# A change to a kernel

A Trainium2 kernel in Tile. Each change is traced through the code before it is run; then its result is given, and at the end why.

## The inputs

From the reference program:

~~~python
D_MODEL = 1024
BATCH = 1
SEQ = 1024
DEPTH = 1
GRID_W = 64
CTX_LEN = 256
N_FOURIER_GROUPS = 4
FOURIER_GROUP_W = 128
FOURIER_W = N_FOURIER_GROUPS * FOURIER_GROUP_W
N_HEADS = 8
QK_NOPE = 64
QK_ROPE = 32
HEAD_QK = QK_NOPE + QK_ROPE
V_DIM = 64
Q_LORA = 256
KV_LORA = 128
MLA_W = N_HEADS * V_DIM
N_BRANCH = 2
D_FF = 4 * D_MODEL
D_IN = FOURIER_W + Q_LORA + KV_LORA + QK_ROPE + N_BRANCH * D_MODEL
ROPE_THETA = 10000.0
Q_BLOCK = 128
EPS = 1e-6
kernel_name = "hybrid_fourier_mla_dit_block"
_drawn_inputs = setup_inputs
def setup_inputs(seed: int = 0) -> dict:
    key = jax.random.key(seed)
    ks = jax.random.split(key, 24)
    D, L = D_MODEL, DEPTH
    def w(k, shape, fan_in, mult=1.0):
        return jax.random.normal(k, shape, jnp.float32) * (mult * fan_in ** -0.5)
    def gain(k, shape):
        return 1.0 + 0.05 * jax.random.normal(k, shape, jnp.float32)
    return {
        "x": jax.random.normal(ks[0], (BATCH, SEQ, D), jnp.float32),
        "c": jax.random.normal(ks[1], (BATCH, D), jnp.float32),
        "ctx": jax.random.normal(ks[2], (BATCH, CTX_LEN, D), jnp.float32),
        "c_ctx": jax.random.normal(ks[3], (D,), jnp.float32),
        "ada_w": w(ks[4], (L, D, 6 * D), D, 0.5),
        "ada_b": 0.02 * jax.random.normal(ks[5], (L, 6 * D), jnp.float32),
        "norm1_g": gain(ks[6], (L, D)),
        "norm2_g": gain(ks[7], (L, D)),
        "w_in": w(ks[8], (L, D, D_IN), D),
        "b_gate": 0.02 * jax.random.normal(ks[9], (L, N_BRANCH * D), jnp.float32),
        "w_fourier": w(ks[10], (L, FOURIER_W, D), FOURIER_W),
        "q_norm_g": gain(ks[11], (L, Q_LORA)),
        "w_qb": w(ks[12], (L, Q_LORA, N_HEADS * HEAD_QK), Q_LORA),
        "kv_norm_g": gain(ks[13], (L, KV_LORA)),
        "w_kvb": w(ks[14], (L, KV_LORA, N_HEADS * (QK_NOPE + V_DIM)), KV_LORA),
        "q_gain": gain(ks[15], (L, HEAD_QK)),
        "k_gain": gain(ks[16], (L, HEAD_QK)),
        "w_mla_o": w(ks[17], (L, MLA_W, D), MLA_W),
        "w_out": w(ks[18], (L, D, D), D),
        "w_up": w(ks[19], (L, D, D_FF), D),
        "w_down": w(ks[20], (L, D_FF, D), D_FF),
    }
def setup_inputs(seed=0):
    import zlib
    import numpy as np
    out = dict(_drawn_inputs(seed))
    spreads = {}
    factors = {'ctx': 8.0,
     'c_ctx': 6.662,
     'norm1_g': 7.972,
     'b_gate': 23.109,
     'q_norm_g': 8.0,
     'w_qb': 3.945,
     'kv_norm_g': 8.0,
     'q_gain': 8.0,
     'k_gain': 8.0,
     'norm2_g': 4.965}
    for name, (base, spread) in spreads.items():
        noise = np.random.default_rng([zlib.crc32(name.encode()), seed]).standard_normal(out[name].shape)
        drawn = base * np.exp(spread * noise) if base else spread * noise
        out[name] = __import__('jax').numpy.asarray(drawn.astype(out[name].dtype))
    for name, factor in factors.items():
        out[name] = (out[name] * factor).astype(out[name].dtype)
    return out
~~~

## The kernel

This version passes the check below.

~~~python
import math
from contextlib import ExitStack, nullcontext
import concourse.bass as bass
import concourse.tile as tile
from concourse import mybir
from concourse._compat import with_exitstack
from concourse.masks import make_identity
F32 = mybir.dt.float32
F32R = mybir.dt.float32r
F16 = mybir.dt.float16
BF16 = mybir.dt.bfloat16
I32 = mybir.dt.int32
AF = mybir.ActivationFunctionType
ALU = mybir.AluOpType
AX = mybir.AxisListType
P = 128
T = 1024
HF = 512
NC_ = 256
KB = 8
NH = 8
EPS = 1e-6
ADAB, N1G, N2G, BG, QNG, KVNG, QG, KG, KN = 0, 48, 56, 64, 80, 82, 83, 84, 85
LN_PS = 14.0 * math.log(2.0)
@with_exitstack
def hybrid_layer_kernel(ctx, tc, xT, ctxT, cvec, cctx, adaw, smalls, w_in4, w_in, w_qb, w_kvk, w_kvv, w_fo, w_f64,
                        w_mo, w_out, w_up, w_dn, tab, cch, sch, cpos, spos, alt, out):
    nc = tc.nc
    cst = ctx.enter_context(tc.tile_pool(name="cst", bufs=1))
    heap = ctx.enter_context(tc.tile_pool(name="heap", bufs=1))
    ps = ctx.enter_context(tc.tile_pool(name="ps", bufs=1, space=bass.MemoryType.PSUM))
    dp = ctx.enter_context(tc.tile_pool(name="dp", bufs=1, space=bass.MemoryType.DRAM))
    cnt = [0]
    def nm(s):
        cnt[0] += 1
        return f"{s}{cnt[0]}"
    def U(shape=(P, HF), dt=F32):
        return heap.tile(list(shape), dt, name=nm("u"), tag="u", bufs=58)
    def Tm(shape=(P, HF), dt=F32):
        return heap.tile(list(shape), dt, name=nm("t"), tag="t", bufs=8)
    def AB(shape, dt=F32):
        return heap.tile(list(shape), dt, name=nm("ab"), tag="ab", bufs=5)
    PB = {"p0": 2, "p1": 2, "p2": 2, "p4": 2}
    CYC = ["p0", "p1", "p2", "p4"]
    cyc = [0]
    def PS(tag=None, shape=(P, HF)):
        if tag is None:
            tag = CYC[cyc[0] % 4]
            cyc[0] += 1
        return ps.tile(list(shape), F32, name=nm("ps"), tag=tag, bufs=PB[tag])
    def D(shape, dt=F32):
        return dp.tile(list(shape), dt, name=nm("d"))
    def f32(ap):
        return ap.bitcast(F32)
    def mm(o, l, r, start, stop):
        return nc.tensor.matmul(o, lhsT=l, rhs=r, start=start, stop=stop)
    def mm3(o, trip, start=True, stop=True):
        n = len(trip)
        m0 = None
        for i, (lh, ll, rh, rl) in enumerate(trip):
            m = mm(o, lh, rh, start and i == 0, False)
            m0 = m0 or m
            mm(o, lh, rl, False, False)
            mm(o, ll, rh, False, stop and i == n - 1)
        return m0.ins
    def tt(o, a, b, op, eng=None):
        (eng or nc.vector).tensor_tensor(out=o, in0=a, in1=b, op=op)
    def stt(o, a, s, b, op0, op1):
        nc.vector.scalar_tensor_tensor(out=o, in0=a, scalar=s, in1=b, op0=op0, op1=op1)
    def act(o, i, f, **k):
        nc.scalar.activation(out=o, in_=i, func=f, **k)
    def split(src, h, l, eng=None):
        act(h, src, AF.Copy)
        tt(l, src, f32(h), ALU.subtract, eng)
    def wsplit(src, rows=P, cols=T, eng=None):
        raw = heap.tile([rows, cols], F32, name=nm("wr"), tag="wr", bufs=2)
        nc.sync.dma_start(out=raw, in_=src)
        h = heap.tile([rows, cols], F32R, name=nm("wh"), tag="wh", bufs=3)
        l = heap.tile([rows, cols], F32R, name=nm("wl"), tag="wl", bufs=3)
        split(raw, h, l, eng)
        return h, l
    def rchain(pin, inv, rows, n, mk):
        v = mk((rows, n))
        nc.vector.tensor_scalar(out=v, in0=pin, scalar1=inv, scalar2=EPS, op0=ALU.mult, op1=ALU.add)
        y = mk((rows, n))
        act(y, v, AF.Abs_reciprocal_sqrt)
        s = mk((rows, n))
        act(s, y, AF.Square)
        stt(v, v, -0.5, s, ALU.mult, ALU.mult)
        stt(s, v, 1.5, y, ALU.add, ALU.mult)
        return s
    sm = cst.tile([P, 86], F32, name="sm")
    nc.sync.dma_start(out=sm, in_=smalls)
    ones = cst.tile([P, P], F32, name="ones")
    nc.vector.memset(ones, 1.0)
    onesr = cst.tile([P, P], F32R, name="onesr")
    act(onesr, ones, AF.Copy)
    ident = cst.tile([P, P], F32, name="ident")
    make_identity(nc, ident)
    adam = cst.tile([P, 48], F32, name="adam")
    adac = cst.tile([P, 16], F32, name="adac")
    ax = cst.tile([P, 8], F32, name="ax")
    ac = cst.tile([P, 8], F32, name="ac")
    ax2 = cst.tile([P, 8], F32, name="ax2")
    g1h = cst.tile([P, 8], F32, name="g1h")
    bg2 = cst.tile([P, 16], F32, name="bg2")
    nc.vector.tensor_scalar_mul(out=bg2, in0=sm[:, BG:BG + 16], scalar1=0.5)
    qgs = cst.tile([P, 1], F32, name="qgs")
    nc.vector.tensor_scalar_mul(out=qgs, in0=sm[:, QG:QG + 1], scalar1=96.0 ** -0.5)
    lnps = cst.tile([P, 1], F32, name="lnps")
    nc.vector.memset(lnps, LN_PS)
    selq = cst.tile([P, 15], F32, name="selq")
    nc.vector.memset(selq, 0.0)
    nc.vector.memset(selq[:, 7:8], 1.0)
    selk = cst.tile([P, 14], F32, name="selk")
    nc.vector.memset(selk, 0.0)
    nc.vector.memset(selk[0:64, 6:7], 1.0)
    nc.vector.memset(selk[64:128, 7:8], 1.0)
    def ada(sil, blk, col, mk="wr"):
        bias = sm[:, ADAB + blk:ADAB + blk + 1]
        if mk == "u":
            for i in range(2):
                raw = U()
                nc.sync.dma_start(out=raw, in_=adaw[blk][:, i * HF:(i + 1) * HF])
                junk = Tm((P, HF), BF16)
                nc.vector.tensor_tensor_reduce(out=junk, in0=raw, in1=sil[i], scale=1.0,
                                               scalar=col if i else bias, op0=ALU.mult, op1=ALU.add, accum_out=col)
            return
        raw = AB((P, T)) if mk == "ab" else heap.tile([P, T], F32, name=nm("wr"), tag="wr", bufs=2)
        nc.sync.dma_start(out=raw, in_=adaw[blk])
        junk = Tm((P, T), BF16)
        nc.vector.tensor_tensor_reduce(out=junk, in0=raw, in1=sil, scale=1.0, scalar=bias,
                                       op0=ALU.mult, op1=ALU.add, accum_out=col)
    def stats_mm(o, sqs):
        for i, s in enumerate(sqs):
            mm(o, ones, s, i == 0, i == len(sqs) - 1)
    def modul(xk, a, R, b, h, l, n=HF, pool=False):
        t = Tm((P, n))
        stt(t, xk, a, R, ALU.mult, ALU.mult)
        if pool:
            act(t, t, AF.Identity, bias=b)
            split(t, h, l, nc.gpsimd)
            return
        act(h, t, AF.Identity, bias=b)
        stt(l, t, b, f32(h), ALU.add, ALU.subtract)
    gate_d = [[D([P, HF]) for _ in range(2)] for _ in range(16)]
    wq_d = [[D([96, HF]) for _ in range(2)] for _ in range(NH)]
    CN = [HF, HF, NC_]
    wk_d = [[D([P, CN[c]]) for c in range(3)] for _ in range(4)]
    kro_d = [D([32, CN[c]]) for c in range(3)]
    rq_d = [D([8, HF]) for _ in range(2)]
    rk_d = [D([8, CN[c]]) for c in range(3)]
    p_d = [D([P, 514]) for _ in range(2)] + [D([4, 514])]
    q_d = [D([P, HF]) for _ in range(2)]
    sil = heap.tile([P, T], F32, name="sil", tag="sil", bufs=1)
    nc.sync.dma_start(out=sil, in_=cvec.broadcast_to([P, T]))
    act(sil, sil, AF.Silu)
    silc = U(), U()
    hxh = [[None, None] for _ in range(KB)]
    hxl = [[None, None] for _ in range(KB)]
    def x_load(half, k):
        x = U()
        nc.sync.dma_start(out=x, in_=xT[k][:, half * HF:(half + 1) * HF])
        return x
    def x_sq(pst, x, j):
        sq = [Tm(), Tm()]
        for i in range(2):
            act(sq[i], x[i], AF.Square)
        tt(sq[0], sq[0], sq[1], ALU.add)
        mm(pst, ones, sq[0], j == 0, j == KB // 2 - 1)
    def hx_make(k, half, pool):
        h, l = U(dt=F32R), U(dt=F32R)
        modul(xs[half][k], ax[:, k:k + 1], R01[half], adam[:, k:k + 1], h, l, pool=pool)
        hxh[k][half], hxl[k][half] = h, l
    def ada1(k):
        ada(sil, 8 + k, adam[:, 8 + k:9 + k], "ab")
        stt(ax[:, k:k + 1], adam[:, 8 + k:9 + k], 1.0, sm[:, N1G + k:N1G + k + 1], ALU.add, ALU.mult)
        ada(sil, k, adam[:, k:k + 1], "ab")
    wk8 = []
    wpair = [None]
    def wk_load(k):
        raw = Tm()
        nc.sync.dma_start(out=raw, in_=w_in4[k])
        if k < 6:
            if k % 2 == 0:
                wpair[0] = (heap.tile([P, 2, HF], F32R, name=nm("wh"), tag="wh", bufs=3),
                            heap.tile([P, 2, HF], F32R, name=nm("wl"), tag="wl", bufs=3))
            h, l = wpair[0][0][:, k % 2], wpair[0][1][:, k % 2]
        else:
            h, l = U(dt=F32R), U(dt=F32R)
        split(raw, h, l, nc.gpsimd)
        wk8.append((h, l))
    xs, R01 = [[], []], []
    for half in range(2):
        pst = PS("p2")
        for j in range(KB // 2):
            xs[half] += [x_load(half, 2 * j), x_load(half, 2 * j + 1)]
            x_sq(pst, xs[half][2 * j:2 * j + 2], j)
            if j == 1 and half == 0:
                for i in range(2):
                    nc.sync.dma_start(out=silc[i], in_=cctx[:, i * HF:(i + 1) * HF].broadcast_to([P, HF]))
                    act(silc[i], silc[i], AF.Silu)
            if j == 3:
                ada1(half)
                wk_load(half)
        R01.append(rchain(pst, 1.0 / T, P, HF, U))
    acc4 = [[PS(t) for t in ("p0", "p1", "p2", "p4")] for _ in range(2)]
    for k in range(KB):
        if k + 2 < KB:
            ada1(k + 2)
            wk_load(k + 2)
        for half in range(2):
            hx_make(k, half, half == 0)
        for b in range(4):
            wh, wl = wk8[k]
            for half in range(2):
                mm3(acc4[half][b], [(wh[:, b * P:(b + 1) * P], wl[:, b * P:(b + 1) * P], hxh[k][half], hxl[k][half])],
                    k == 0, k == KB - 1)
    def wlist(w):
        return [w[0][:, k * P:(k + 1) * P] for k in range(KB)], [w[1][:, k * P:(k + 1) * P] for k in range(KB)]
    def blk_mm(o, w, ah, al):
        wh, wl = w if isinstance(w[0], list) else wlist(w)
        mm3(o, [(wh[k], wl[k], ah[k], al[k]) for k in range(len(ah))])
    hx_h = [[hxh[k][hf] for k in range(KB)] for hf in range(2)]
    hx_l = [[hxl[k][hf] for k in range(KB)] for hf in range(2)]
    kvl_h, kvl_l = [None] * 3, [None] * 3
    ql_h = [[None] * 2, [None] * 2]
    ql_l = [[None] * 2, [None] * 2]
    krsq = [None] * 3
    def copy_out(pt, n, mk):
        raw = mk((P, n))
        act(raw, pt[:, :n], AF.Copy)
        return raw
    def kv_evac(raw, c):
        n = CN[c]
        sq = Tm((P, n))
        act(sq, raw, AF.Square)
        pst = PS("p0")
        mm(pst[:, :n], ones, sq, True, True)
        R = rchain(pst[:, :n], 1.0 / P, P, n, Tm)
        stt(raw, raw, sm[:, KVNG:KVNG + 1], R, ALU.mult, ALU.mult)
        kvl_h[c], kvl_l[c] = U((P, n), F32R), U((P, n), F32R)
        split(raw, kvl_h[c], kvl_l[c])
    def kr_evac(pt, c):
        n = CN[c]
        sq = U((P, n))
        act(sq[64:96], pt[64:96, :n], AF.Square)
        krsq[c] = sq
        o = Tm((P, n))
        if c < 2:
            t2 = Tm((P, n))
            tb = Tm()
            nc.sync.dma_start(out=tb, in_=tab[:, c * HF:(c + 1) * HF])
            stt(o[64:96], pt[64:96, :n], sm[64:96, KG:KG + 1], tb[64:96], ALU.mult, ALU.mult)
            stt(t2[64:96], pt[96:128, :n], sm[96:128, KG:KG + 1], tb[96:128], ALU.mult, ALU.mult)
            tt(o[64:96], o[64:96], t2[64:96], ALU.add)
        else:
            nc.vector.tensor_scalar_mul(out=o[64:96], in0=pt[64:96, :n], scalar1=sm[64:96, KG:KG + 1])
        nc.sync.dma_start(out=kro_d[c], in_=o[64:96])
    def ql_evac(pts, c):
        raws, sqs = pts, []
        for raw in raws:
            sq = Tm()
            act(sq, raw, AF.Square)
            sqs.append(sq)
        pst = PS("p0")
        stats_mm(pst, sqs)
        R = rchain(pst, 1.0 / 256, P, HF, Tm)
        for i in range(2):
            stt(raws[i], raws[i], sm[:, QNG + i:QNG + i + 1], R, ALU.mult, ALU.mult)
            ql_h[c][i], ql_l[c][i] = U(dt=F32R), U(dt=F32R)
            split(raws[i], ql_h[c][i], ql_l[c][i])
    kvr = [copy_out(acc4[c][0], HF, U) for c in range(2)]
    for c in range(2):
        kr_evac(acc4[c][1], c)
    qlr = [[copy_out(p, HF, U) for p in acc4[c][2:4]] for c in range(2)]
    for c in range(2):
        kv_evac(kvr[c], c)
        ql_evac(qlr[c], c)
    ccht = cst.tile([P, 65], F32, name="ccht")
    nc.sync.dma_start(out=ccht, in_=cch)
    scht = cst.tile([P, 64], F32, name="scht")
    nc.sync.dma_start(out=scht, in_=sch)
    Ah, Al = AB((P, 4, 260), F32R), AB((P, 4, 260), F32R)
    Bh, Bl = AB((P, 4, 256), F32R), AB((P, 4, 256), F32R)
    a5 = U((1, 2, 260), F32R)
    gcyc = [0]
    def gtag():
        gcyc[0] += 1
        return ("p0", "p1")[gcyc[0] % 2]
    def f_group(g):
        w = wsplit(w_in[4 + g])
        pts = []
        for hf in (1, 0):
            p = PS(gtag())
            blk_mm(p, w, hx_h[hf], hx_l[hf])
            pts.append(p)
            if hf == 1:
                f1 = Tm()
                act(f1, p, AF.Copy)
        p0 = pts[1]
        fe, fo = Tm(), Tm()
        act(fe[:, 0:1], p0[:, 0:1], AF.Copy)
        nc.gpsimd.memset(fo[:, 0:1], 0.0)
        tt(fe[:, 1:], p0[:, 1:], f1[:, 1:], ALU.add)
        tt(fo[:, 1:], p0[:, 1:], f1[:, 1:], ALU.subtract)
        pa, pb = PS("p2"), PS("p2")
        pav = pa[:, 0:260].rearrange("p (n c) -> p n c", c=65)
        pbv = pb[:, 0:256].rearrange("p (n c) -> p n c", c=64)
        p5 = PS("p1")
        mm(p5[0:1, 0:65], f1[:, 0:1], ccht, True, True)
        for n in range(4):
            mm(pav[:, n], fe[:, n * P:(n + 1) * P], ccht, True, True)
            mm(pbv[:, n], fo[:, n * P:(n + 1) * P], scht, True, True)
        for o, i in ((Ah[:, :, g * 64:(g + 1) * 64], pav[:, :, 0:64]), (Ah[:, :, 256 + g:257 + g], pav[:, :, 64:65]),
                     (Bh[:, :, g * 64:(g + 1) * 64], pbv),
                     (a5[:, 0, g * 64:(g + 1) * 64], p5[0:1, 0:64]), (a5[:, 0, 256 + g:257 + g], p5[0:1, 64:65])):
            act(o, i, AF.Copy)
        for o, i, h in ((Al[:, :, g * 64:(g + 1) * 64], pav[:, :, 0:64], Ah[:, :, g * 64:(g + 1) * 64]),
                        (Al[:, :, 256 + g:257 + g], pav[:, :, 64:65], Ah[:, :, 256 + g:257 + g]),
                        (Bl[:, :, g * 64:(g + 1) * 64], pbv, Bh[:, :, g * 64:(g + 1) * 64]),
                        (a5[:, 1, g * 64:(g + 1) * 64], p5[0:1, 0:64], a5[:, 0, g * 64:(g + 1) * 64]),
                        (a5[:, 1, 256 + g:257 + g], p5[0:1, 64:65], a5[:, 0, 256 + g:257 + g])):
            tt(o, i, f32(h), ALU.subtract)
    def gate_run(ids):
        seq = [(i, hf) for i in ids[:-2] for hf in range(2)] + [(i, hf) for hf in range(2) for i in ids[-2:]]
        ws = {ids[0]: wlist(wsplit(w_in[8 + ids[0]]))}
        for n, (i, hf) in enumerate(seq):
            for j in seq[n + 1:n + 2] + seq[n + 2:n + 3] * (seq[n + 1:n + 2] != [] and seq[n + 1][1] == 1):
                if j[0] not in ws:
                    ws[j[0]] = wlist(wsplit(w_in[8 + j[0]]))
            w = ws[i]
            p = PS("p4")
            for k in range(KB):
                mm3(p, [(w[0][k], w[1][k], hx_h[hf][k], hx_l[hf][k])], k == 0, k == KB - 1)
                if k < KB - 1:
                    yield
            g = heap.tile([P, HF], F32, name=nm("g"), tag="g", bufs=1)
            act(g, p, AF.Tanh, scale=0.5, bias=bg2[:, i:i + 1])
            nc.sync.dma_start(out=gate_d[i][hf], in_=g)
            yield
    def gate(i, after=(None, None)):
        w = wsplit(w_in[8 + i])
        for hf in range(2):
            p = PS("p4")
            with (tc.issue_after(after[hf]) if after[hf] is not None else nullcontext()):
                blk_mm(p, w, hx_h[hf], hx_l[hf])
            g = heap.tile([P, HF], F32, name=nm("g"), tag="g", bufs=1)
            act(g, p, AF.Tanh, scale=0.5, bias=bg2[:, i:i + 1])
            nc.sync.dma_start(out=gate_d[i][hf], in_=g)
    def dft_c():
        th, tl = [], []
        for n in range(4):
            raw = Tm((P, 514))
            nc.sync.dma_start(out=raw, in_=cpos[n])
            h, l = U((P, 514), F32R), U((P, 514), F32R)
            split(raw, h, l)
            th.append(h)
            tl.append(l)
        raw = Tm((1, 514))
        nc.sync.dma_start(out=raw, in_=alt)
        ar = Tm((1, 514), F32R)
        act(ar, raw, AF.Copy)
        for m, (lo, hi) in enumerate(((0, 128), (128, 256), (256, 260))):
            M = hi - lo
            s = Tm((M, 514))
            for c0, c1 in ((0, 258), (258, 514)):
                p = PS("p2")
                o = p[0:M, 0:c1 - c0]
                mm3(o, [(Ah[:, n, lo:hi], Al[:, n, lo:hi], th[n][:, c0:c1], tl[n][:, c0:c1]) for n in range(4)],
                    True, False)
                mm(o, a5[:, 0, lo:hi], ar[:, c0:c1], False, False)
                mm(o, a5[:, 1, lo:hi], ar[:, c0:c1], False, True)
                act(s[:, c0:c1], o, AF.Copy)
            nc.sync.dma_start(out=p_d[m], in_=s)
    def dft_s():
        th, tl = [], []
        for n in range(4):
            raw = Tm()
            nc.sync.dma_start(out=raw, in_=spos[n])
            h, l = U((P, HF), F32R), U((P, HF), F32R)
            split(raw, h, l)
            th.append(h)
            tl.append(l)
        for m in range(2):
            p = PS("p2")
            mm3(p, [(Bh[:, n, m * P:(m + 1) * P], Bl[:, n, m * P:(m + 1) * P], th[n], tl[n]) for n in range(4)])
            s = Tm()
            act(s, p, AF.Copy)
            nc.sync.dma_start(out=q_d[m], in_=s)
    def context():
        for k in range(KB):
            ada(silc, 8 + k, adac[:, 8 + k:9 + k], "u")
            stt(ac[:, k:k + 1], adac[:, 8 + k:9 + k], 1.0, sm[:, N1G + k:N1G + k + 1], ALU.add, ALU.mult)
            ada(silc, k, adac[:, k:k + 1], "u")
            yield
        cr = []
        pst = PS("p0")
        for j in range(4):
            c = U((P, 2, NC_))
            for i in range(2):
                nc.sync.dma_start(out=c[:, i], in_=ctxT[2 * j + i])
            cr.append(c)
            sq = Tm((P, 2, NC_))
            act(sq, c, AF.Square)
            for i in range(2):
                mm(pst[:, :NC_], ones, sq[:, i], j == 0 and i == 0, j == 3 and i == 1)
        R = rchain(pst[:, :NC_], 1.0 / T, P, NC_, Tm)
        yield
        hch, hcl = [], []
        for j in range(4):
            h, l = U((P, 2, NC_), F32R), U((P, 2, NC_), F32R)
            for i in range(2):
                k = 2 * j + i
                modul(cr[j][:, i], ac[:, k:k + 1], R, adac[:, k:k + 1], h[:, i], l[:, i], NC_)
                hch.append(h[:, i])
                hcl.append(l[:, i])
        for b, ev in ((0, kv_evac), (1, kr_evac)):
            w = wsplit(w_in[b])
            p = PS("p2")
            blk_mm(p[:, :NC_], w, hch, hcl)
            ev(copy_out(p, NC_, Tm) if ev is kv_evac else p, 2)
            yield
    VT = [None] * 5
    inv8 = cst.tile([P, 8], F32, name="inv8")
    def kv_prep():
        wv = Tm()
        nc.sync.dma_start(out=wv, in_=w_kvv)
        sq = Tm()
        act(sq, wv, AF.Square, scale=sm[:, KVNG:KVNG + 1])
        s8 = cst.tile([P, 8], F32, name="s8")
        nc.vector.tensor_reduce(out=s8, in_=sq.rearrange("p (h d) -> p h d", d=64), op=ALU.add, axis=AX.X)
        p8 = PS("p0")
        mm(p8[:, 0:8], ones, s8, True, True)
        nc.vector.tensor_scalar(out=s8, in0=p8[:, 0:8], scalar1=float(P), scalar2=1e-30, op0=ALU.mult, op1=ALU.max)
        act(s8, s8, AF.Sqrt)
        nc.vector.tensor_single_scalar(out=inv8.bitcast(I32), in_=s8.bitcast(I32), scalar=0x7F800000,
                                       op=ALU.bitwise_and)
        nc.vector.reciprocal(out=s8, in_=inv8)
        nc.vector.tensor_scalar_mul(out=s8, in0=s8, scalar1=2.0 ** 14)
        nc.vector.tensor_scalar_mul(out=inv8, in0=inv8, scalar1=2.0 ** -14)
        tt(wv.rearrange("p (h d) -> p h d", d=64), wv.rearrange("p (h d) -> p h d", d=64),
           s8.unsqueeze(2).broadcast_to([P, 8, 64]), ALU.mult)
        wvh, wvl = U(dt=F32R), U(dt=F32R)
        split(wv, wvh, wvl)
        wk = Tm()
        nc.sync.dma_start(out=wk, in_=w_kvk)
        wkh, wkl = U(dt=F32R), U(dt=F32R)
        split(wk, wkh, wkl)
        yield
        for j in range(5):
            VT[j] = AB((P, 2, 8, 129), F16)
            nc.gpsimd.memset(VT[j][:, :, :, 64:65], 1.0)
            for i in range(2):
                tb = 2 * j + i
                c, o = tb // 4, (tb % 4) * P
                p = PS("p2")
                mm3(p, [(kvl_h[c][:, o:o + P], kvl_l[c][:, o:o + P], wvh, wvl),])
                pv = p.rearrange("p (h d) -> p h d", d=64)
                act(VT[j][:, i, :, 0:64], pv, AF.Copy)
                tt(VT[j][:, i, :, 65:129], pv, VT[j][:, i, :, 0:64], ALU.subtract)
            yield
        for c in range(3):
            n = CN[c]
            pst = PS("p0")
            mm(pst[0:8, :n], ones[64:96, 0:8], krsq[c][64:96, :], True, False)
            for pr in range(4):
                p = PS("p2")
                mm3(p[:, :n], [(wkh[:, pr * P:(pr + 1) * P], wkl[:, pr * P:(pr + 1) * P], kvl_h[c], kvl_l[c])])
                sq = Tm((P, n))
                act(sq, p[:, :n], AF.Square)
                mm(pst[0:8, :n], selk[:, 6 - 2 * pr:14 - 2 * pr], sq, False, pr == 3)
                w = Tm((P, n))
                act(w, p[:, :n], AF.Copy, scale=sm[:, KN:KN + 1])
                nc.sync.dma_start(out=wk_d[pr][c], in_=w)
                if pr % 2 == 1:
                    yield
            r = rchain(pst[0:8, :n], 1.0 / 96, 8, n, Tm)
            nc.sync.dma_start(out=rk_d[c], in_=r)
    qmarks = []
    def q_prep():
        wqh, wql = [], []
        for i in range(4):
            raw = Tm()
            nc.sync.dma_start(out=raw, in_=w_qb[i])
            h, l = U(dt=F32R), U(dt=F32R)
            split(raw, h, l)
            wqh.append(h)
            wql.append(l)
        yield
        for c in range(2):
            pst = PS("p0")
            tb = Tm()
            nc.sync.dma_start(out=tb, in_=tab[:, c * HF:(c + 1) * HF])
            for h in range(NH):
                p = PS("p2")
                trip = []
                for kb in range(2):
                    o = (h % 2) * 256 + kb * P
                    trip.append((wqh[h // 2][:, o:o + P], wql[h // 2][:, o:o + P], ql_h[c][kb], ql_l[c][kb]))
                qmarks.append(mm3(p, trip))
                sq = Tm()
                act(sq[0:96], p[0:96], AF.Square)
                mm(pst[0:8], selq[0:96, 7 - h:15 - h], sq[0:96], h == 0, h == NH - 1)
                w = Tm()
                stt(w[0:96], p[0:96], qgs[0:96], tb[0:96], ALU.mult, ALU.mult)
                t2 = Tm()
                stt(t2[64:96], p[96:128], qgs[96:128], tb[96:128], ALU.mult, ALU.mult)
                tt(w[64:96], w[64:96], t2[64:96], ALU.add, nc.gpsimd)
                nc.sync.dma_start(out=wq_d[h][c], in_=w[0:96])
                yield
            r = rchain(pst[0:8], 1.0 / 96, 8, HF, Tm)
            nc.sync.dma_start(out=rq_d[c], in_=r)
            yield c
    def ada_rest(b0, b1):
        for blk in range(b0, b1):
            col = adam[:, blk:blk + 1]
            if blk % 3 == 0:
                pr = cst.tile([P, 2], F32, name="pr", bufs=2)
                for i in range(2):
                    raw = U()
                    nc.sync.dma_start(out=raw, in_=adaw[blk][:, i * HF:(i + 1) * HF])
                    tt(raw, raw, sil[:, i * HF:(i + 1) * HF], ALU.mult, nc.gpsimd)
                    act(raw, raw, AF.Copy, accum_out=pr[:, i:i + 1])
                stt(col, pr[:, 0:1], sm[:, ADAB + blk:ADAB + blk + 1], pr[:, 1:2], ALU.add, ALU.add)
            else:
                ada([sil[:, i * HF:(i + 1) * HF] for i in range(2)], blk, col, "u")
            yield
    cx = context()
    for g in range(4):
        f_group(g)
        next(cx)
        next(cx)
    for _ in cx:
        pass
    ag = ada_rest(16, 40)
    dft_c()
    for _ in range(4):
        next(ag)
    dft_s()
    for _ in kv_prep():
        next(ag, None)
    khs = [[U((97, CN[c]), F32R) for c in range(3)] for _ in range(2)]
    kls = [[U((108, 514), F32R) for c in range(3)] for _ in range(2)]
    for a in range(2):
        for c in range(3):
            for o in range(0, CN[c], P):
                act(khs[a][c][96:97, o:o + P], ones[96:97, :], AF.Copy)
    qhs = [[None, None] for _ in range(NH)]
    qls = [[None, None] for _ in range(NH)]
    nid = cst.tile([P, P], F32, name="nid")
    nc.vector.tensor_scalar_mul(out=nid, in0=ident, scalar1=-1.0)
    def khats(h):
        kh, kl = khs[h % 2], kls[h % 2]
        for c in range(3):
            n = CN[c]
            w = Tm((96, n))
            nc.sync.dma_start(out=w[0:64], in_=wk_d[h // 2][c][(h % 2) * 64:(h % 2) * 64 + 64, :])
            nc.sync.dma_start(out=w[64:96], in_=kro_d[c])
            r = Tm((96, n))
            nc.sync.dma_start(out=r, in_=rk_d[c][h:h + 1, :].broadcast_to([96, n]))
            tt(w, w, r, ALU.mult, nc.gpsimd)
            act(kh[c][0:96], w, AF.Copy)
            tt(kl[c][0:96, 0:n], w, f32(kh[c][0:96]), ALU.subtract)
            yield
    def qhats(h, c):
        w = Tm((96, HF))
        nc.sync.dma_start(out=w, in_=wq_d[h][c])
        r = Tm((96, HF))
        nc.sync.dma_start(out=r, in_=rq_d[c][h:h + 1, :].broadcast_to([96, HF]))
        tt(w, w, r, ALU.mult, nc.gpsimd)
        qhs[h][c] = U((97, HF), F32R)
        qls[h][c] = U((96, HF), F32R)
        act(qhs[h][c][0:96], w, AF.Copy)
        tt(qls[h][c], w, f32(qhs[h][c][0:96]), ALU.subtract)
        yield
    def smax(h, c):
        kh = khs[h % 2]
        mx = cst.tile([P, 4, 3], F32, name="mx", bufs=2)
        for qb in range(4):
            for kc in range(3):
                n = CN[kc]
                p = PS("p0")
                mm(p[:, :n], qhs[h][c][0:96, qb * P:(qb + 1) * P], kh[kc][0:96], True, True)
                nc.vector.reduce_max(out=mx[:, qb, kc:kc + 1], in_=p[:, :n], axis=AX.X)
                yield
        m4 = cst.tile([P, 4], F32, name="m4", bufs=2)
        nc.vector.reduce_max(out=m4, in_=mx, axis=AX.X)
        dg = Tm((P, 4, P), F32R)
        tt(dg, nid.unsqueeze(1).broadcast_to([P, 4, P]), m4.unsqueeze(2).broadcast_to([P, 4, P]), ALU.mult)
        yield
        yield
        p = PS("p0")
        mm(p, onesr, dg.rearrange("p a b -> p (a b)"), True, True)
        act(qhs[h][c][96:97, :], p[96:97, :], AF.Copy)
        yield
    FH = 6
    def prepared():
        for h in range(NH):
            for c in range(2):
                if c == 0:
                    yield from khats(h)
                yield from qhats(h, c)
                yield from smax(h, c)
            if h == FH:
                yield from fmap_prep()
    Ph, Pl, Qh, Ql = [], [], [], []
    def fmap_prep():
        for src, n, hs, ls in ((p_d[0], 514, Ph, Pl), (p_d[1], 514, Ph, Pl), (q_d[0], HF, Qh, Ql),
                               (q_d[1], HF, Qh, Ql)):
            raw = Tm((P, n))
            nc.sync.dma_start(out=raw, in_=src)
            h, l = U((P, n), F32R), U((P, n), F32R)
            split(raw, h, l)
            hs.append(h)
            ls.append(l)
            yield
    def stack(src, n, lo, o):
        raw, h, all_ = Tm((4, n)), Tm((4, n), F32R), Tm((108, n))
        nc.sync.dma_start(out=raw, in_=src)
        for i in range(3):
            if i != lo:
                nc.sync.dma_start(out=all_[96 + 4 * i:100 + 4 * i], in_=src)
        split(raw, h, raw)
        yield
        nc.sync.dma_start(out=all_[96 + 4 * lo:100 + 4 * lo], in_=raw)
        act(o[96:108, 0:n], all_[96:108], AF.Copy)
    P4 = kls[0][2]
    W4 = kls[0][0:2]
    def stacks():
        yield from stack(p_d[2], 514, 1, P4)
        yield
        for i in range(2):
            yield from stack(w_f64[:, i * HF:(i + 1) * HF], HF, 2, W4[i])
            yield
    att = [None, None]
    at_d = [[D([P, HF]) for _ in range(2)] for _ in range(4)]
    attTh = [[None, None] for _ in range(4)]
    attTl = [[None, None] for _ in range(4)]
    ei = [0]
    marks = []
    def score(h, c, kb):
        kh, kl = khs[h % 2], kls[h % 2]
        kc, o = kb // 4, (kb % 4) * P
        p = PS("p1")
        m = mm(p, kh[kc][0:97, o:o + P], qhs[h][c][0:97], True, False)
        if kb in (0, 5):
            marks.append(m.ins)
        mm(p, kh[kc][0:96, o:o + P], qls[h][c], False, False)
        mm(p, kl[kc][0:96, o:o + P], qhs[h][c][0:96], False, True)
        p32 = Tm()
        pp = heap.tile([P, 2, HF], F16, name=nm("pp"), tag="pp", bufs=5)
        i = ei[0]
        ei[0] += 1
        if i % 4:
            act(pp[:, 0], p, AF.Exp, bias=lnps)
        act(p32, p, AF.Exp, bias=lnps)
        if i % 4 == 0:
            nc.vector.tensor_copy(out=pp[:, 0], in_=p32)
        tt(pp[:, 1], p32, pp[:, 0], ALU.subtract, nc.vector if i % 3 == 0 else nc.gpsimd)
        return pp
    pvs = {}
    later = [None]
    def weigh(h, c, kb, pp, lo):
        if kb == 0 and not lo:
            pvs[h, c] = [PS("p2", (P, 2, 256)) for _ in range(2)]
        for qb in range(4):
            o_ = pvs[h, c][qb // 2][:, qb % 2]
            v = VT[kb // 2][:, kb % 2, h]
            if lo:
                mm(o_[:, 0:65], pp[:, 1, qb * P:(qb + 1) * P], v[:, 0:65], False, kb == 9 and qb % 2 == 1)
            else:
                mm(o_[:, 0:129], pp[:, 0, qb * P:(qb + 1) * P], v, kb == 0 and qb % 2 == 0, False)
        if not (lo and kb == 9):
            return
        pv = pvs.pop((h, c))
        if h % 2 == 0:
            att[c] = U((P, 4, P))
        for j in range(2):
            rs = cst.tile([P, 2, 1], F32, name="rs", bufs=2)
            nc.vector.reciprocal(out=rs, in_=pv[j][:, :, 64:65])
            nc.vector.tensor_scalar_mul(out=rs, in0=rs, scalar1=inv8[:, h:h + 1])
            o12 = Tm((P, 2, 2, 64))
            o1, o2 = o12[:, 0], o12[:, 1]
            tt(o2, pv[j][:, :, 65:129], rs.broadcast_to([P, 2, 64]), ALU.mult)
            tt(o1, pv[j][:, :, 0:64], rs.broadcast_to([P, 2, 64]), ALU.mult)
            tt(att[c][:, 2 * j:2 * j + 2, (h % 2) * 64:(h % 2) * 64 + 64], o1, o2, ALU.add,
               nc.vector if h == NH - 1 else nc.gpsimd)
        if h % 2 == 1:
            later[0] = (h // 2, c)
    def att_tr(cb, c):
        p = PS("p0")
        for qb in range(4):
            nc.tensor.transpose(out=p[:, qb * P:(qb + 1) * P], in_=att[c][:, qb, :], identity=ident)
        if cb == 3:
            attTh[cb][c], attTl[cb][c] = U(dt=F32R), U(dt=F32R)
            split(p, attTh[cb][c], attTl[cb][c])
            return
        o = Tm()
        nc.vector.tensor_copy(out=o, in_=p)
        nc.sync.dma_start(out=at_d[cb][c], in_=o)
    side = prepared()
    done = [0]
    def advance(n):
        while done[0] < n:
            done[0] += 1
            next(side, None)
    NB, NQ = 5, 4
    GS, GE = 0, 134
    c_ = 0
    st = stacks()
    for i, m in enumerate(q_prep()):
        if i % 2 == 1:
            next(st, None)
        if m == 0:
            c_ = i
        if i % 2 == 0:
            next(ag, None)
        if c_ and i > c_ + 1:
            advance((i - c_ - 1) * 2)
    advance(19)
    wf = [None] * 4
    def wf_load(dp_):
        raw = heap.tile([P, 2, 512], F32, name=nm("wr"), tag="wr", bufs=2)
        nc.sync.dma_start(out=raw, in_=w_fo[dp_].rearrange("p (a c) -> p a c", a=2))
        weh = heap.tile([P, 2, 512], F32R, name=nm("wh"), tag="wh", bufs=3)
        wel = heap.tile([P, 2, 512], F32R, name=nm("wl"), tag="wl", bufs=3)
        for i, op in enumerate((ALU.add, ALU.subtract)):
            s = Tm()
            tt(s, raw[:, 0], raw[:, 1], op, nc.gpsimd)
            split(s, weh[:, i], wel[:, i])
        wf[dp_] = weh, wel
    yfs = [None] * KB
    def fmap_run():
        wf_load(0)
        for d in range(KB):
            weh, wel = wf[d // 2]
            w0 = (d % 2) * 256
            if d % 2 == 0 and d < 6:
                wf_load(d // 2 + 1)
            us = Tm((P, 514))
            for c0, c1 in ((0, 258), (258, 514)):
                p = PS("p4")
                o = p[:, 0:c1 - c0]
                for m in range(2):
                    mm3(o, [(weh[:, 0, w0 + m * P:w0 + (m + 1) * P], wel[:, 0, w0 + m * P:w0 + (m + 1) * P],
                             Ph[m][:, c0:c1], Pl[m][:, c0:c1])], m == 0, False)
                    yield
                mm(o, W4[d // 4][96:108, (d % 4) * P:(d % 4 + 1) * P], P4[96:108, c0:c1], False, True)
                act(us[:, c0:c1], o, AF.Copy)
                yield
            pvv = PS("p4")
            for m in range(2):
                mm3(pvv, [(weh[:, 1, w0 + m * P:w0 + (m + 1) * P], wel[:, 1, w0 + m * P:w0 + (m + 1) * P],
                           Qh[m], Ql[m])], m == 0, m == 1)
                if m == 0:
                    yield
            vs = Tm()
            act(vs, pvv, AF.Copy)
            yf = [U(), U()]
            tt(yf[0], us[:, 0:512], pvv, ALU.subtract)
            tt(yf[1][:, 1:], us[:, 1:512], vs[:, 1:], ALU.add, nc.gpsimd)
            nc.vector.tensor_copy(out=yf[1][:, 0:1], in_=us[:, 512:513])
            for c in range(2):
                tf = Tm()
                nc.sync.dma_start(out=tf, in_=gate_d[d][c])
                stt(yf[c], tf, 1.0, yf[c], ALU.add, ALU.mult)
            yfs[d] = yf
            yield
    qm = [qmarks[min(15, 4 * i // 2)] for i in range(2 * NQ)]
    gm = [None] * (2 * NB) + qm
    for i in range(NB + NQ):
        gate(i, gm[2 * i:2 * i + 2])
    gates = gate_run(list(range(NB + NQ, 16)))
    ngate = (16 - NB - NQ) * 16
    gdone = 0
    fm = fmap_run()
    FS, FE = 136, 186
    fdone = 0
    steps = [(h, c, kb) for h in range(NH) for c in range(2) for kb in range(10)]
    pps = {}
    NS = len(steps)
    def hi(n):
        if 0 <= n < NS:
            weigh(*steps[n], pps[n], False)
    def lo(n):
        if 0 <= n < NS:
            weigh(*steps[n], pps.pop(n), True)
    def fill(a, e, tot, n, done):
        return max(0, min(tot, -(-(n + 1 - a) * tot // (e - a))) - done)
    with tc.manual_schedule(engines={mybir.EngineType.PE}):
        for n in range(NS + 2):
            j = n % 10
            if n < NS:
                pps[n] = score(*steps[n])
            want = 19 + (36 * (n + 1) + 19) // 20 + min(8, n + 1)
            advance((want + done[0]) // 2)
            if j == 3:
                lo(n - 3)
            if j != 2:
                lo(n - 2)
            fills = fill(GS, GE, ngate, n, gdone)
            gdone += fills
            for _ in range(fills):
                next(gates, None)
            fills = fill(FS, FE, 64, n, fdone)
            fdone += fills
            for _ in range(fills):
                next(fm, None)
            if j == 2:
                hi(n - 2)
            if j != 1:
                hi(n - 1)
            if j == 4 and later[0]:
                att_tr(*later[0])
                later[0] = None
            advance(want)
    att_tr(*later[0])
    for _ in side:
        pass
    atn = 0
    def at_load():
        nonlocal atn
        cb, c = atn // 2, atn % 2
        atn += 1
        raw = U()
        nc.sync.dma_start(out=raw, in_=at_d[cb][c])
        attTh[cb][c], attTl[cb][c] = U(dt=F32R), U(dt=F32R)
        split(raw, attTh[cb][c], attTl[cb][c])
    for _ in ag:
        pass
    stt(ax2, adam[:, 32:40], 1.0, sm[:, N2G:N2G + 8], ALU.add, ALU.mult)
    nc.vector.tensor_scalar_mul(out=g1h, in0=adam[:, 16:24], scalar1=0.5)
    for i, _ in enumerate(fm):
        if i % 3 == 2 and atn < 6:
            at_load()
    while atn < 6:
        at_load()
    yh = [[None, None] for _ in range(KB)]
    yl = [[None, None] for _ in range(KB)]
    for d in range(KB):
        if d % 2 == 0:
            wo = wsplit(w_mo[d // 2])
        w0 = (d % 2) * 512
        for c in range(2):
            tf = yfs[d][c]
            ta = Tm()
            nc.sync.dma_start(out=ta, in_=gate_d[8 + d][c])
            pa = PS()
            mm3(pa, [(wo[0][:, w0 + kb * P:w0 + (kb + 1) * P], wo[1][:, w0 + kb * P:w0 + (kb + 1) * P],
                      attTh[kb][c], attTl[kb][c]) for kb in range(4)])
            stt(ta, ta, 1.0, pa, ALU.add, ALU.mult)
            tt(tf, tf, ta, ALU.add)
            yh[d][c], yl[d][c] = U(dt=F32R), U(dt=F32R)
            split(tf, yh[d][c], yl[d][c])
    x1 = [[None, None] for _ in range(KB)]
    h2h = [[None] * KB, [None] * KB]
    h2l = [[None] * KB, [None] * KB]
    def out_proj(c):
        ss = AB((P, HF))
        for d in range(KB):
            w = wsplit(w_out[d])
            p = PS()
            blk_mm(p, w, [yh[k][c] for k in range(KB)], [yl[k][c] for k in range(KB)])
            xr = Tm()
            nc.sync.dma_start(out=xr, in_=xT[d][:, c * HF:(c + 1) * HF])
            x1[d][c] = U()
            stt(x1[d][c], p, g1h[:, d:d + 1], xr, ALU.mult, ALU.add)
            if d == 0:
                act(ss, x1[d][c], AF.Square)
            else:
                sq = Tm()
                act(sq, x1[d][c], AF.Square)
                tt(ss, ss, sq, ALU.add, nc.gpsimd if d < 6 else nc.vector)
        pst = PS()
        mm(pst, ones, ss, True, True)
        R = rchain(pst, 1.0 / T, P, HF, lambda s: AB(s))
        return R
    def h2_make(c, R):
        for k in range(KB):
            h, l = U(dt=F32R), U(dt=F32R)
            modul(x1[k][c], ax2[:, k:k + 1], R, adam[:, 24 + k:25 + k], h, l)
            h2h[c][k], h2l[c][k] = h, l
    for c in range(2):
        R = out_proj(c)
        h2_make(c, R)
    for _ in ada_rest(40, 48):
        pass
    CH = 4
    for f0 in range(0, 32, CH):
        hh = [[None, None] for _ in range(CH)]
        hl = [None] * CH
        for f in range(CH):
            w = wsplit(w_up[f0 + f])
            hl[f] = AB((P, 2, HF), F32R)
            for c in range(2):
                p = PS()
                blk_mm(p, w, h2h[c], h2l[c])
                r = Tm()
                act(r, p, AF.Relu)
                s = Tm()
                tt(s, r, r, ALU.mult)
                hh[f][c] = U(dt=F32R)
                split(s, hh[f][c], hl[f][:, c])
        for dq in range(4):
            w = wsplit(w_dn[f0 // CH * 4 + dq])
            for dd in range(2):
                d = 2 * dq + dd
                for c in range(2):
                    p = PS()
                    mm3(p, [(w[0][:, f * 256 + dd * P:f * 256 + (dd + 1) * P],
                             w[1][:, f * 256 + dd * P:f * 256 + (dd + 1) * P], hh[f][c], hl[f][:, c])
                            for f in range(CH)])
                    stt(x1[d][c], p, adam[:, 40 + d:41 + d], x1[d][c], ALU.mult, ALU.add)
                    if f0 == 32 - CH:
                        nc.sync.dma_start(out=out[d][:, c * HF:(c + 1) * HF], in_=x1[d][c])
def _layout(i):
    import numpy as np
    f = np.float32
    a = {k: np.asarray(v) for k, v in i.items()}
    perm = np.concatenate([np.arange(513), np.arange(1023, 512, -1)])
    rot = np.concatenate([np.arange(8, 16), np.arange(0, 8), np.arange(24, 32), np.arange(16, 24)])
    sign = np.repeat(np.array([-1.0, 1.0, -1.0, 1.0]), 8)
    o = {}
    o["xT"] = a["x"][0].T[:, perm].reshape(8, 128, 1024)
    o["ctxT"] = a["ctx"][0].T.reshape(8, 128, 256)
    o["cvec"] = a["c"].reshape(1, 1024)
    o["cctx"] = a["c_ctx"].reshape(1, 1024)
    o["adaw"] = a["ada_w"][0].T.reshape(48, 128, 1024)
    def cols(v):
        return v.reshape(-1, 128).T
    def gcol(g):
        return np.concatenate([g, g[64:][rot]]).reshape(128, 1)
    o["smalls"] = np.concatenate([
        cols(a["ada_b"][0]), cols(a["norm1_g"][0]), cols(a["norm2_g"][0]), cols(a["b_gate"][0]),
        cols(a["q_norm_g"][0]), cols(a["kv_norm_g"][0]), gcol(a["q_gain"][0]), gcol(a["k_gain"][0]),
        np.concatenate([a["k_gain"][0][:64]] * 2).reshape(128, 1)], axis=1)
    w = a["w_in"][0]
    kr = w[:, 896:928]
    blocks = [w[:, 768:896], np.concatenate([np.zeros((1024, 64), f), kr, kr[:, rot]], axis=1), w[:, 512:640],
              w[:, 640:768]] + [w[:, 128 * g:128 * g + 128] for g in range(4)] + \
             [w[:, 928 + 128 * g:1056 + 128 * g] for g in range(16)]
    def tiles(bl):
        return np.stack([b.reshape(-1, 128, b.shape[1]).transpose(1, 0, 2).reshape(128, -1) for b in bl])
    o["w_in"] = tiles(blocks)
    o["w_in4"] = o["w_in"][:4].reshape(4, 128, 8, 128).transpose(2, 1, 0, 3).reshape(8, 128, 512)
    q = a["w_qb"][0].reshape(256, 8, 96)
    q = np.concatenate([q, q[:, :, 64:][:, :, rot]], axis=2)
    q = q.reshape(2, 128, 4, 2, 128).transpose(2, 1, 3, 0, 4)
    o["w_qb"] = q.reshape(4, 128, 512)
    kvb = a["w_kvb"][0].reshape(128, 8, 128)
    o["w_kvk"] = kvb[:, :, :64].reshape(128, 512)
    o["w_kvv"] = kvb[:, :, 64:].reshape(128, 512)
    wf = a["w_fourier"][0].reshape(4, 128, 1024)
    wa = wf[:, :64].reshape(256, 1024)
    wb = np.concatenate([np.zeros((4, 1, 1024), f), wf[:, :64:-1]], axis=1).reshape(256, 1024)
    ab = np.stack([wa, wb]).reshape(2, 2, 128, 4, 2, 128)
    o["w_fo"] = ab.transpose(3, 2, 0, 4, 1, 5).reshape(4, 128, 1024)
    o["w_f64"] = wf[:, 64]
    mo = a["w_mla_o"][0].reshape(4, 128, 4, 2, 128)
    o["w_mo"] = mo.transpose(2, 1, 3, 0, 4).reshape(4, 128, 1024)
    o["w_out"] = tiles([a["w_out"][0][:, 128 * d:128 * d + 128] for d in range(8)])
    o["w_up"] = tiles([a["w_up"][0][:, 128 * d:128 * d + 128] for d in range(32)])
    dn = a["w_down"][0].reshape(8, 4, 128, 4, 256)
    o["w_dn"] = dn.transpose(0, 3, 2, 1, 4).reshape(32, 128, 1024)
    row = np.repeat(np.arange(16, dtype=f), 64)
    col = np.tile(np.arange(64, dtype=f), 16)
    fr = (f(10000.0) ** (-np.arange(8, dtype=f) / f(8))).astype(f)
    ar, acl = row[:, None] * fr[None], col[:, None] * fr[None]
    ang = np.concatenate([ar, ar, acl, acl], axis=1).astype(np.float64)
    o["tab"] = np.concatenate([np.ones((64, 1024)), np.cos(ang).T, np.sin(ang).T * sign[:, None]])[:, perm].astype(f)
    c = np.arange(128)
    s = 1.0 / math.sqrt(1024 * 128)
    o["cch"] = (np.cos(2 * np.pi * ((c[:, None] * np.arange(65)) % 128) / 128) * s).astype(f)
    o["sch"] = (np.sin(2 * np.pi * ((c[:, None] * np.arange(64)) % 128) / 128) * s).astype(f)
    n = np.arange(512)
    cp = np.zeros((512, 514))
    cp[:, :513] = np.cos(2 * np.pi * ((n[:, None] * np.arange(513)) % 1024) / 1024)
    o["cpos"] = cp.astype(f).reshape(4, 128, 514)
    o["spos"] = np.sin(2 * np.pi * ((n[:, None] * n) % 1024) / 1024).astype(f).reshape(4, 128, 512)
    al = np.zeros((1, 514), f)
    al[0, :513] = 1.0 - 2.0 * (np.arange(513) % 2)
    o["alt"] = al
    return {k: np.ascontiguousarray(v) for k, v in o.items()}, perm
_NAMES = ["xT", "ctxT", "cvec", "cctx", "adaw", "smalls", "w_in4", "w_in", "w_qb", "w_kvk", "w_kvv", "w_fo", "w_f64", "w_mo",
          "w_out", "w_up", "w_dn", "tab", "cch", "sch", "cpos", "spos", "alt"]
def kernel(**inputs):
    import numpy as _np
    import concourse.bacc as _bacc
    import concourse.tile as _tile
    from concourse import mybir as _mybir
    from concourse.bass_utils import run_bass_kernel_spmd as _run
    laid, perm = _layout(inputs)
    nc = _bacc.Bacc("TRN2", target_bir_lowering=False, num_devices=1)
    arrays, args = {}, []
    for name in _NAMES:
        a = laid[name]
        arrays[f"in_{name}_dram"] = a
        args.append(nc.dram_tensor(f"in_{name}_dram", a.shape, _mybir.dt.from_np(a.dtype), kind="ExternalInput").ap())
    args.append(nc.dram_tensor("out_0_dram", (8, 128, 1024), _mybir.dt.float32, kind="ExternalOutput").ap())
    with _tile.TileContext(nc) as tc:
        hybrid_layer_kernel(tc, *args)
    r = _run(nc, [arrays], core_ids=[0])
    got = _np.asarray(r.results[0]["out_0_dram"]).reshape(1024, 1024)
    res = _np.empty((1, 1024, 1024), got.dtype)
    res[0, perm] = got.T
    return res
~~~

## The check

Each version is built for the chip and then run in the instruction-level simulator with its race detector on. The run must end, and the outputs must be finite and agree with the reference within bounds. A version can fail by a data race, a semaphore race, a deadlock, NaN or inf, wrong values, a read of memory that it has not written, or a refusal by the build. The simulator fills memory that was never written with NaN and refuses most reads of bytes that still belong to an earlier tile. Tile gives a tile its slot at its first write; tiles of one tag take their slots in the order in which the code first writes them, while other ready work may be reordered; a deadlock over slots is found when the kernel is built.

## Change 1, to the kernel above

~~~diff
--- before.py
+++ after.py
@@ -550,30 +550,29 @@
     qls = [[None, None] for _ in range(NH)]
     nid = cst.tile([P, P], F32, name="nid")
     nc.vector.tensor_scalar_mul(out=nid, in0=ident, scalar1=-1.0)
-    def khats(h):
+    def khats(h, c):
         kh, kl = khs[h % 2], kls[h % 2]
-        for c in range(3):
-            n = CN[c]
-            w = Tm((96, n))
-            nc.sync.dma_start(out=w[0:64], in_=wk_d[h // 2][c][(h % 2) * 64:(h % 2) * 64 + 64, :])
-            nc.sync.dma_start(out=w[64:96], in_=kro_d[c])
-            r = Tm((96, n))
-            nc.sync.dma_start(out=r, in_=rk_d[c][h:h + 1, :].broadcast_to([96, n]))
-            tt(w, w, r, ALU.mult, nc.gpsimd)
-            act(kh[c][0:96], w, AF.Copy)
-            tt(kl[c][0:96, 0:n], w, f32(kh[c][0:96]), ALU.subtract)
-            yield
+        n = CN[c]
+        w = Tm((96, n))
+        nc.sync.dma_start(out=w[0:64], in_=wk_d[h // 2][c][(h % 2) * 64:(h % 2) * 64 + 64, :])
+        nc.sync.dma_start(out=w[64:96], in_=kro_d[c])
+        r = Tm((96, n))
+        nc.sync.dma_start(out=r, in_=rk_d[c][h:h + 1, :].broadcast_to([96, n]))
+        yield
+        tt(w, w, r, ALU.mult, nc.gpsimd)
+        act(kh[c][0:96], w, AF.Copy)
+        tt(kl[c][0:96, 0:n], w, f32(kh[c][0:96]), ALU.subtract)
     def qhats(h, c):
         w = Tm((96, HF))
         nc.sync.dma_start(out=w, in_=wq_d[h][c])
         r = Tm((96, HF))
         nc.sync.dma_start(out=r, in_=rq_d[c][h:h + 1, :].broadcast_to([96, HF]))
+        yield
         tt(w, w, r, ALU.mult, nc.gpsimd)
         qhs[h][c] = U((97, HF), F32R)
         qls[h][c] = U((96, HF), F32R)
         act(qhs[h][c][0:96], w, AF.Copy)
         tt(qls[h][c], w, f32(qhs[h][c][0:96]), ALU.subtract)
-        yield
     def smax(h, c):
         kh = khs[h % 2]
         mx = cst.tile([P, 4, 3], F32, name="mx", bufs=2)
@@ -583,27 +582,16 @@
                 p = PS("p0")
                 mm(p[:, :n], qhs[h][c][0:96, qb * P:(qb + 1) * P], kh[kc][0:96], True, True)
                 nc.vector.reduce_max(out=mx[:, qb, kc:kc + 1], in_=p[:, :n], axis=AX.X)
-                yield
+                if qb < 3 or kc < 2:
+                    yield
         m4 = cst.tile([P, 4], F32, name="m4", bufs=2)
         nc.vector.reduce_max(out=m4, in_=mx, axis=AX.X)
         dg = Tm((P, 4, P), F32R)
         tt(dg, nid.unsqueeze(1).broadcast_to([P, 4, P]), m4.unsqueeze(2).broadcast_to([P, 4, P]), ALU.mult)
         yield
-        yield
         p = PS("p0")
         mm(p, onesr, dg.rearrange("p a b -> p (a b)"), True, True)
         act(qhs[h][c][96:97, :], p[96:97, :], AF.Copy)
-        yield
-    FH = 6
-    def prepared():
-        for h in range(NH):
-            for c in range(2):
-                if c == 0:
-                    yield from khats(h)
-                yield from qhats(h, c)
-                yield from smax(h, c)
-            if h == FH:
-                yield from fmap_prep()
     Ph, Pl, Qh, Ql = [], [], [], []
     def fmap_prep():
         for src, n, hs, ls in ((p_d[0], 514, Ph, Pl), (p_d[1], 514, Ph, Pl), (q_d[0], HF, Qh, Ql),
@@ -699,12 +687,25 @@
         o = Tm()
         nc.vector.tensor_copy(out=o, in_=p)
         nc.sync.dma_start(out=at_d[cb][c], in_=o)
-    side = prepared()
-    done = [0]
-    def advance(n):
-        while done[0] < n:
-            done[0] += 1
-            next(side, None)
+    FP = 124
+    events = []
+    for h in range(NH):
+        t0 = 20 * (h - 1)
+        for c, ts in ((None, (0, 2)), (0, (0.2, 2.2)), (1, (0.4, 3)), (2, (1.5, 4))):
+            g = qhats(h, 0) if c is None else khats(h, c)
+            events += [(t0 + t, len(events) + i, g) for i, t in enumerate(ts)]
+        g = qhats(h, 1)
+        events += [(t0 + t, len(events) + i, g) for i, t in enumerate((9, 11) if h else (20, 21))]
+        for c in range(2):
+            g = smax(h, c)
+            ts = [t0 + 6 + 9 * c + 0.75 * i if h or not c else 2 + 0.5 * i for i in range(12)]
+            events += [(t, len(events) + i, g) for i, t in enumerate(ts + [ts[-1] + 1.7])]
+    g = fmap_prep()
+    events += [(FP + 1.5 * i, len(events) + i, g) for i in range(4)]
+    events.sort(reverse=True, key=lambda e: e[:2])
+    def advance(t):
+        while events and events[-1][0] <= t:
+            next(events.pop()[2], None)
     NB, NQ = 5, 4
     GS, GE = 0, 134
     c_ = 0
@@ -717,8 +718,8 @@
         if i % 2 == 0:
             next(ag, None)
         if c_ and i > c_ + 1:
-            advance((i - c_ - 1) * 2)
-    advance(19)
+            advance(-20 + 2.4 * (i - c_ - 1))
+    advance(-0.01)
     wf = [None] * 4
     def wf_load(dp_):
         raw = heap.tile([P, 2, 512], F32, name=nm("wr"), tag="wr", bufs=2)
@@ -793,8 +794,7 @@
             j = n % 10
             if n < NS:
                 pps[n] = score(*steps[n])
-            want = 19 + (36 * (n + 1) + 19) // 20 + min(8, n + 1)
-            advance((want + done[0]) // 2)
+            advance(n + 0.3)
             if j == 3:
                 lo(n - 3)
             if j != 2:
@@ -814,10 +814,8 @@
             if j == 4 and later[0]:
                 att_tr(*later[0])
                 later[0] = None
-            advance(want)
+            advance(n + 0.99)
     att_tr(*later[0])
-    for _ in side:
-        pass
     atn = 0
     def at_load():
         nonlocal atn
~~~

### Trace

1. Diff, hunk by hunk.
 - `khats(h, c)` handles one key chunk, with its `yield` moved between the DMAs into `w`, `r` (tag "t", 8 slots) and the multiply, copy and subtract that fill `kh[c][0:96]` and `kl[c][0:96, 0:n]`.
 - `qhats` moves its `yield` the same way; `qhs`/`qls` (tag "u", 58 slots) are written in the second half.
 - `smax` drops the yield after the last chunk, one of the two after `dg`, and the final one. It touches PSUM "p0", `mx`, `m4`, `dg` (tag "t") and row 96 of `qhs`.
 - `prepared`, `side` and `done` go; an `events` list of (time, index, generator) and `advance(t)` replace them.
 - The `q_prep` loop calls `advance(-20 + 2.4 * (i - c_ - 1))`, then `advance(-0.01)`.
 - The main loop calls `advance(n + 0.3)` after `score` and `advance(n + 0.99)` at the end; the final drain of `side` goes.

2. Does each generator get enough `next` calls? `khats` and `qhats` have one yield each and two times each. `smax` yields 11 times among the 12 chunk products; the 12th call does the last product, `m4` and `dg`, then yields; the 13th does the `onesr` product and row 96. The list has 12 times plus `ts[-1] + 1.7`, so 13. `fmap_prep` has four yields and four times; its work precedes each yield. The counts agree.

3. Is the order sound? `events.sort(reverse=True, key=e[:2])` and `pop()` take the smallest time first. Indices are `len(events) + i`, evaluated before the extension, so they are unique and ties never compare generators. `g` is bound inside the list as a value. Names `h`, `c`, `g` at kernel level are shadowed inside the nested functions that use them.

4. First trip, head 0, `t0 = -20`. `qhats(0,0)` at -20 and -18; `khats` second halves at -17.8, -17, -16; `smax(0,0)` from -14 to -5.75, row 96 at -4.05. `q_prep` yields 0 at i=9, so `c_ = 9`; advances run at i=11 (-17.6) to i=18 (-0.8). `wq_d[0][0]` and `rq_d[0]` are written before that yield, so the DMA reads follow. `advance(-0.01)` stops before t=0, and `rq_d[1]` is written during i=18. `qhats(0,1)` at 0 and 1 therefore reads written DRAM. `smax(0,1)` runs 2 to 7.5, row 96 at 9.2; `advance(9.99)` closes n=9 before `score(0,1,0)` at n=10. Every operand of the first scores is written.

5. General head: `khats` finishes at t0+4, `qhats(h,0)` at t0+2, `smax(h,0)` reads from t0+6 and ends at t0+15.95; score of (h,0) begins at t0+20. `qhats(h,1)` ends at t0+11, `smax(h,1)` spans t0+15 to t0+24.95; its scores begin at t0+30. Head 7: t0=120, last event 144.95, before n=150. Nothing remains for the removed drain.

6. Could `khats(h)` overwrite `khs[h % 2]` while head h-2 still needs it? The first overwrite is at t0+2.2; head h-2's last score is n = t0-1, and its `smax` ended far earlier. Tile tracks the WAR in program order. Row 96 of `khs` and rows 96:108 of `kls[0]` (`P4`, `W4`) are outside `[0:96]`. Closed.

7. Tag "t" is the serious question: can 8 slots deadlock? At t0+1.5 in program order the held pairs are `qhats(h,0)`, chunk 0, chunk 1, chunk 2: 8 tiles. Then `score` at n=t0+2 wants `p32`, a ninth. The two `qhats` tiles are released by its second half at t0+2, which is coded after that `score`. Those instructions are a gpsimd multiply, an ACT copy into `qhs` and a subtract; they need no new "t" tile, no PE result and no `p32`. Later ready work may be reordered ahead, so the slots come free and `p32` follows. PE is fixed in code order, but the release needs no later PE instruction.

8. The same in other places. n=0: `qhats(0,1)`, `qhats(1,0)`, chunks 0 and 1 make 8 by 0.99; `p32` at n=1 waits for `qhats(0,1)`'s second half at t=1, again free of "t" and PE. In `q_prep` at i=11, `tb` is also held: 1 + 8 = 9, so chunk 2's `r` waits on `qhats(0,0)`'s second half, which is likewise independent. The stack generator's third stack finishes at i=11 before the advance, so its tiles do not add to this. At n=t0+1, `o12` twice beside 6 held tiles plus `p32`: `p32` and `o12` release through earlier products and elementwise work. In the main loop the only long-held tiles that need PE are `dg` (for example 143.25 to 144.95) and `us`, at most two together. No cycle appears.

9. Tag "u": does the waiting `qhats` second half always get slots? At i=11: hx 32, `khs` 6, `kls[0]` 3, `wq` 8, the c=1 `ql` 4, new `qhs`/`qls` 2 = 55, plus 2 for `ada_rest` = 57 of 58. In the loop: 32 + 12 + three query pairs 6 + `att` 2 = 52. At 124 to 128.5 fmap adds 8, but the first half of hx (16 tiles) is last used after 96 of 112 gate fills, about n=115, giving 44. The `yf` tiles start at 136, after the gates end at 134. This fits.

10. `mx` and `m4` have 2 slots: `smax(0,1)` (2 to 7.5) overlaps `smax(1,0)` (from 6), two live; `smax(1,1)` begins at 15. "p0" tiles are evacuated within one step, and `q_prep`'s `pst` keeps one of two slots while `smax` uses the other.

11. fmap: `Ph`…`Ql` are filled by 128.5, and `fmap_run` first indexes them at n=136. The instructions keep their operands and engines; only their times differ, so legality and arithmetic are unchanged.

12. Forecast: the riskiest new access is the ninth "t" tile, `p32`, coded before the release of `qhats`'s `w` and `r`; `tt(w, w, r, ALU.mult, nc.gpsimd)` and the copies after it depend on neither, so they can go first. Program order elsewhere writes each operand before its read. A pass is expected, with slot deadlock the residual risk.

Verdict before the run: it passes the check (chance of passing: 85 in 100).

### Result

The version passed the check.

## Why change 1 passed

A near version produced NaN or inf:

~~~text
NonfiniteError: d65_160 has 49152 nan elements, 100%
~~~

From that version to this one:

~~~diff
--- before.py
+++ after.py
@@ -696,9 +696,9 @@
             events += [(t0 + t, len(events) + i, g) for i, t in enumerate(ts)]
         g = qhats(h, 1)
-        events += [(t0 + t, len(events) + i, g) for i, t in enumerate((9, 11))]
+        events += [(t0 + t, len(events) + i, g) for i, t in enumerate((9, 11) if h else (20, 21))]
         for c in range(2):
             g = smax(h, c)
-            ts = [t0 + 6 + 9 * c + 0.75 * i for i in range(12)]
-            events += [(t, len(events) + i, g) for i, t in enumerate(ts + [ts[-1] + 2])]
+            ts = [t0 + 6 + 9 * c + 0.75 * i if h or not c else 2 + 0.5 * i for i in range(12)]
+            events += [(t, len(events) + i, g) for i, t in enumerate(ts + [ts[-1] + 1.7])]
     g = fmap_prep()
     events += [(FP + 1.5 * i, len(events) + i, g) for i in range(4)]
~~~

The weakest place is head 0's second query half. `qhats(0, 1)` reads `rq_d[1]`, and `q_prep` writes that only after its second pass over the eight heads, in the step that yields at i=18. The advances inside the `q_prep` loop start at i=11, so anything timed low enough is coded ahead of that write. The deciding rule comes from the code: the event time fixes where the DMA stands in the program, and a read coded before the only write finds unwritten DRAM, which the check fills with NaN.

The near version used `enumerate((9, 11))` for every head. With `t0 = -20` the first half sat at -11. `advance(-20 + 2.4 * (i - c_ - 1))` with `c_ = 9` gives -10.4 at i=14, four steps before the write. The message fits exactly: counting `nm` calls through `gate_d` (32), `wq_d` (16), `wk_d` (12) and `kro_d` (3) makes `rq_d` d64 and d65, so d65 is `rq_d[1]`; its read is broadcast to 96 by 512, which is 49152 elements.

`(9, 11) if h else (20, 21)` puts the halves at 0 and 1. `advance(-0.01)` stops short of 0, so both are coded after i=18. `2 + 0.5 * i` then keeps `smax(0, 1)` behind them, and its last call at 9.2 precedes the scores at n=10.

On a chip. No chip run of this version is shown, and a pass in the simulator leaves that open.

The trace in hindsight. Step 4 decided it: it placed the write of `rq_d[1]` at i=18, `qhats(0,1)` at 0 and 1, and the row-96 write at 9.2 before n=10. The read of `rq_d[1]` in `qhats(0,1)` is the very point where the near version failed. Two numbers are off. Step 9 says "about n=115" for the last use of the first hx half; `fill` reaches 96 of 112 at n=113, since 114·112/134 is 95.3, rounded up to 96. The total of 44 stands. Step 9 also says that the `yf` tiles start at 136; that is the first `fmap_run` step, and `yf` is first written in its eighth step, at n=141, still after the last gate step at n=132. The result settles the doubt of steps 7 and 8: the build found no deadlock over the ninth "t" tile. Steps 7 and 8 rested on the stated rule that other ready work may be reordered ahead of a tile that lacks a slot.

To carry over. When hand-timed events replace one sequential generator, check for the first head, whose times fall inside the producer loop, that each DRAM read is coded after the loop step that writes that buffer, above all for a result written only at the end of a pass.
